# A change to a kernel

A Trainium2 kernel in Tile. Each change is traced through the code before it is run; then its result is given, and at the end why.

## The inputs

From the reference program:

~~~python
D_MODEL = 2048
BATCH = 1
SEQ = 512
DEPTH = 2
D_MIX = D_MODEL
CONV_W = D_MIX // 4
CONV_K = 3
SB_HEADS = 8
SB_HD = 128
SB_W = SB_HEADS * SB_HD
SB_BLOCK = 128
GLA_HEADS = 4
GLA_W = D_MIX - CONV_W - SB_W
GLA_DV = GLA_W // GLA_HEADS
GLA_DK = GLA_DV // 2
GLA_LR = 16
GLA_TAU = 16.0
GLA_CHUNK = 64
EPS = 1e-6
IN_SPLITS = (CONV_W,) * 4 + (SB_W,) * 4 + (GLA_HEADS * GLA_DK,) * 2 + (GLA_W,) * 2 + (GLA_LR,)
N_IN = sum(IN_SPLITS)
kernel_name = "hybrid_conv_stickbreak_gla_parallel"
_drawn_inputs = setup_inputs
def setup_inputs(seed: int = 0) -> dict:
    key = jax.random.key(seed)
    ks = jax.random.split(key, 12)
    f32 = jnp.float32
    n = lambda k, shape: jax.random.normal(k, shape, f32)
    x = n(ks[0], (BATCH, SEQ, D_MODEL))
    norm_g = 1.0 + 0.02 * n(ks[1], (DEPTH, D_MODEL))
    w_in = n(ks[2], (DEPTH, D_MODEL, N_IN)) * D_MODEL ** -0.5
    conv_w = n(ks[3], (DEPTH, CONV_K, CONV_W)) * CONV_K ** -0.5
    conv_b = 0.02 * n(ks[4], (DEPTH, CONV_W))
    sb_qn_g = 1.0 + 0.02 * n(ks[5], (DEPTH, SB_HD))
    sb_kn_g = 1.0 + 0.02 * n(ks[6], (DEPTH, SB_HD))
    gla_w_up = n(ks[7], (DEPTH, GLA_LR, GLA_HEADS * GLA_DK)) * GLA_LR ** -0.5
    gla_b_up = 0.02 * n(ks[8], (DEPTH, GLA_HEADS * GLA_DK))
    gla_on_g = 1.0 + 0.02 * n(ks[9], (DEPTH, GLA_DV))
    w_out = n(ks[10], (DEPTH, D_MIX, D_MODEL)) * (D_MIX ** -0.5) * 0.5
    return {"x": x, "norm_g": norm_g, "w_in": w_in, "conv_w": conv_w, "conv_b": conv_b,
            "sb_qn_g": sb_qn_g, "sb_kn_g": sb_kn_g, "gla_w_up": gla_w_up, "gla_b_up": gla_b_up,
            "gla_on_g": gla_on_g, "w_out": w_out}
def setup_inputs(seed=0):
    import zlib
    import numpy as np
    out = dict(_drawn_inputs(seed))
    spreads = {}
    factors = {'norm_g': 4.135,
     'conv_b': 26.472,
     'sb_qn_g': 35.278,
     'sb_kn_g': 35.661,
     'gla_b_up': 63.602,
     'gla_on_g': 64.0}
    for name, (base, spread) in spreads.items():
        noise = np.random.default_rng([zlib.crc32(name.encode()), seed]).standard_normal(out[name].shape)
        drawn = base * np.exp(spread * noise) if base else spread * noise
        out[name] = __import__('jax').numpy.asarray(drawn.astype(out[name].dtype))
    for name, factor in factors.items():
        out[name] = (out[name] * factor).astype(out[name].dtype)
    return out
~~~

## The kernel

This version passes the check below. Parts that the changes do not touch are left out, as marked.

~~~python
import concourse.bass as bass
import concourse.tile as tile
from concourse import bass_isa, mybir
from concourse._compat import with_exitstack
F32 = mybir.dt.float32
F16 = mybir.dt.float16
BF16 = mybir.dt.bfloat16
I32 = mybir.dt.int32
U8 = mybir.dt.uint8
AF = mybir.ActivationFunctionType
ALU = mybir.AluOpType
AX = mybir.AxisListType
LNEXP = "natural_log_exp_and_others"
PSUM = bass.MemoryType.PSUM
DRAM = bass.MemoryType.DRAM
P = 128
EPS = 1e-6
TAU = 16.0
XBITS = 8.0
RED = bass_isa.ReduceOp
CV_H, CV_B, CV_C, CV_G = 0, 512, 1024, 1536
SB_Q, SB_K, SB_V, SB_G = 2048, 3072, 4096, 5120
GL_Q, GL_K, GL_V, GL_G, GL_LR = 6144, 6400, 6656, 7168, 7680
QUICK = ((3, 4, 6), (3, 4, 5, 6))
CHUNKS = ((((3, 0), (2, 512)), (3, 2)), (((0, 0), (1, 128)), (0, 1)))
@with_exitstack
def hybrid_trunk(ctx, tc, x, norm_g, w_in, conv_w, conv_b, sb_qn_g, sb_kn_g,
                 gla_w_up, gla_b_up, gla_on_g, w_out, out):
    nc = tc.nc
    V, S, G, T = nc.vector, nc.scalar, nc.gpsimd, nc.tensor
    depth, D = norm_g.shape
    seq = x.shape[1]
    KT = D // P
    NT = seq // P
    HK = KT // 2
    GW = 256
    LR = 16
    GX = GW + LR
    NG = D // GW
    const = ctx.enter_context(tc.tile_pool(name="const", bufs=1))
    stage = ctx.enter_context(tc.tile_pool(name="stage", bufs=2))
    wpool = ctx.enter_context(tc.tile_pool(name="wpool", bufs=3))
    big = ctx.enter_context(tc.tile_pool(name="big", bufs=4))
    work = ctx.enter_context(tc.tile_pool(name="work", bufs=2))
    small = ctx.enter_context(tc.tile_pool(name="small", bufs=2))
    psp = ctx.enter_context(tc.tile_pool(name="psp", bufs=3, space=PSUM))
    psz = ctx.enter_context(tc.tile_pool(name="psz", bufs=2, space=PSUM))
    psm = ctx.enter_context(tc.tile_pool(name="psm", bufs=1, space=PSUM))
    dram = ctx.enter_context(tc.tile_pool(name="dram", bufs=1, space=DRAM))
    uid = [0]
    def nm(s):
        uid[0] += 1
        return f"{s}_{uid[0]}"
    def sm(n, tag, bufs=None):
        return small.tile([P, n], F32, tag=tag, name=nm(tag), bufs=bufs)
    def wk(shape, tag, bufs=None, dt=F32):
        return work.tile(shape, dt, tag=tag, name=nm(tag), bufs=bufs)
    def newbig(tag, shape, dt):
        return big.tile(shape, dt, tag="big", name=nm(tag))
    def bank(pool, tag):
        return pool.tile([P, 512], F32, tag=tag, name=nm("ps" + tag))
    def bank2():
        return psz.tile([P, 2, 512], F32, tag="z", name=nm("psz"))
    S.preload_act_table_set(LNEXP)
    xin = x.rearrange("b s d -> (b s) d")
    xs = dram.tile([seq, D], F32, tag="xs", name="xs")
    xt = [newbig("x", [P, 2, D], F32) for _ in range(2)]
    def xload(t):
        nc.sync.dma_start(xt[t // 2][:, t % 2, :], xin[t * P:(t + 1) * P, :])
    grow = wk([4, D // 4], "e")
    nc.sync.dma_start(grow, norm_g[0].rearrange("(r c) -> r c", r=4))
    ngr = const.tile([P, depth, KT], F32, tag="ngr", name="ngr")
    S.dma_start(ngr, norm_g.rearrange("l (p k) -> p l k", k=KT))
    xload(0)
    order = tc.manual_schedule(engines={mybir.EngineType.DVE, mybir.EngineType.Activation})
    order.__enter__()
    ones = const.tile([P, 1], F32, tag="ones", name="ones")
    V.memset(ones, 1.0)
    epst = const.tile([P, 1], F32, tag="epst", name="epst")
# ... lines 80 to 88 left out
    ident = const.tile([P, P], F32, tag="ident", name="ident")
    V.tensor_scalar(ident, colno, pno, None, ALU.is_equal)
    LEV = [64, 32, 16, 8, 4, 2, 1, 0]
    masks = const.tile([P, len(LEV), P], U8, tag="masks", name="masks")
    def make_masks():
        bits = wk([P, 2, P], "e", dt=I32)
        V.tensor_copy(bits[:, 0, :], colno)
        V.tensor_copy(bits[:, 1, :], pno.to_broadcast([P, P]))
        V.tensor_tensor(bits[:, 0, :], bits[:, 0, :], bits[:, 1, :], ALU.bitwise_xor)
        far = bits[:, 1, :].bitcast(F32)
        V.tensor_copy(far, bits[:, 0, :])
        V.tensor_scalar(bits[:, 1, :], bits[:, 1, :], 0x7F800000, None, ALU.bitwise_and)
        for li, h in enumerate(LEV):
            V.tensor_scalar(masks[:, li, :], far, float(h), None, ALU.is_equal)
    avg = const.tile([P, 1], F32, tag="avg", name="avg")
    G.memset(avg, 1.0 / P)
    HT = P // 2
    def gains(l):
        gb = [wk([P, D // 2], "g") for _ in range(2)]
        for h in range(2):
            S.dma_start(gb[h], norm_g[l, h * (D // 2):(h + 1) * (D // 2)].partition_broadcast(P))
        return gb
    NP = depth * (12 + 4 + 1 + 1 + 2 + 1)
# ... lines 112 to 126 left out
    par = const.tile([P, NP], F32, tag="par", name="par")
    def pcol(k, i):
        return par[:, base[k] + i:base[k] + i + 1]
    def allmax(src, n, tag):
        gm = sm(n, tag + "gm")
        G.partition_all_reduce(gm, src, P, RED.absmax)
        return gm
    def pow2(dst, m, lift, tag):
        c = sm(dst.shape[-1], tag + "pc")
        V.tensor_scalar(c, m, 2.0 ** -90, None, ALU.max)
        V.tensor_scalar(c.bitcast(I32), c.bitcast(I32), 0x7F800000, None, ALU.bitwise_and)
        V.tensor_scalar(dst, c, 2.0 ** lift, None, ALU.mult)
    def rsqrt(dst, src, scale, n, tag):
        r0 = sm(n, tag + "r0")
        S.activation(r0, src, AF.Ln, scale=scale, bias=epst)
        S.activation(r0, r0, AF.Exp, scale=-0.5)
        m = sm(n, tag + "rm")
        V.tensor_scalar(m, src, scale, EPS, ALU.mult, ALU.add)
        t = sm(n, tag + "rt")
        V.scalar_tensor_tensor(t, r0, -0.5, r0, ALU.mult, ALU.mult)
        V.tensor_tensor(t, t, m, ALU.mult)
        V.scalar_tensor_tensor(dst, t, 1.5, r0, ALU.add, ALU.mult)
    identb = const.tile([P, P], BF16, tag="identb", name="identb")
# ... lines 150 to 152 left out
    def gain_bits(i):
        S.activation(g3[:, i, :], grow, AF.Copy)
        if i < 2:
            V.tensor_tensor(grow, grow, g3[:, i, :], ALU.subtract)
    gps_ = [bank2(), bank2()]
    def spread(h):
        for a in range(2):
            r = 2 * h + a
            for i in range(3):
                T.matmul(gps_[h][:, a, :], identb[:4, r:r + 1].to_broadcast([4, P]), g3[:, i, :], start=i == 0,
                         stop=i == 2)
    def gain_copy(h):
        gb.append(wk([P, D // 2], "g"))
        S.activation(gb[h], gps_[h].rearrange("p a c -> p (a c)"), AF.Copy)
    xun = const.tile([P, depth], F32, tag="xun", name="xun")
    kg = const.tile([P, depth, P], F32, tag="kg", name="kg")
    zun = const.tile([P, depth], F32, tag="zun", name="zun")
    nzun = const.tile([P, depth], F32, tag="nzun", name="nzun")
    nbu = const.tile([P, depth, 2], F32, tag="nbu", name="nbu")
    onmax = const.tile([P, depth], F32, tag="onmax", name="onmax")
    gmx = sm(depth, "gmx")
    gain_bits(0)
    V.tensor_reduce(gmx, ngr, AX.X, ALU.max, apply_absolute_value=True)
# ... lines 176 to 186 left out
    xsc = const.tile([P, depth], F32, tag="xsc", name="xsc")
# ... lines 188 to 190 left out
    cmask = const.tile([P, P], BF16, tag="cmask", name="cmask")
    V.tensor_scalar(cmask, colno, pno, -1e30, ALU.is_ge, ALU.mult)
    after = const.tile([P, P], BF16, tag="after", name="after")
# ... lines 194 to 199 left out
            V.tensor_reduce(onmax[:, l:l + 1], pcol("on", l), AX.X, ALU.max, apply_absolute_value=True)
# ... lines 201 to 225 left out
        for gi in range(NG):
# ... lines 227 to 232 left out
    def load(i):
        with tc.high_priority():
            load_(i)
    staged, whole, peak, scales = {}, {}, {}, {}
    def junk(n):
        return wk([P, HK * GX], "junk", 1, dt=U8)[:, :n]
    def fetch(i):
        l, src, cols = specs[i]
        staged[i] = st = []
        whole[i] = stage.tile([P, KT, GX], F32, tag="st", name=nm("st"))
# ... lines 243 to 251 left out
    def wmax(i, h):
        n = sum(c[1] for c in specs[i][2])
        if h == 0:
            peak[i] = sm(2, "wm")
        S.activation(junk(HK * n).rearrange("p (k n) -> p k n", k=HK), staged[i][h][:, :, :n], AF.Square,
                     accum_out=peak[i][:, h:h + 1])
    def wscale(i):
# ... lines 259 to 276 left out
        u = sm(1, "wu", bufs=6)
        V.tensor_tensor(u, p2, mixun[l] if src is w_out else xun[:, l:l + 1], ALU.mult)
        loaded[i] = ([], u)
        scales[i] = sc
    def wpeak0(part):
        if part == 0:
            peak[0] = sm(3, "wm0")
        if part < 2:
            ks = slice(0, HK) if part == 0 else slice(HK // 2, HK)
            n = (ks.stop - ks.start) * GW
            S.activation(junk(n).rearrange("p (k n) -> p k n", n=GW), staged[0][part][:, ks, :GW], AF.Square,
                         accum_out=peak[0][:, part:part + 1])
        else:
            V.tensor_reduce(peak[0][:, 2:3], staged[0][1][:, :HK // 2, :GW], AX.XY, ALU.max,
                            apply_absolute_value=True)
    def whi0(h, q, eng):
        if q == 0:
            wh = wpool.tile([P, HK, GX], F16, tag="wh", name=nm("wh"))
            wl = wpool.tile([P, HK, GX], F16, tag="wl", name=nm("wl"))
            loaded[0][0].append((wh, wl))
        wh = loaded[0][0][h][0]
        ks = slice(q * (HK // 2), (q + 1) * (HK // 2))
        if eng is S:
            S.activation(wh[:, ks, :GW], staged[0][h][:, ks, :GW], AF.Copy, scale=scales[0])
        else:
            V.tensor_scalar(wh[:, ks, :GW], staged[0][h][:, ks, :GW], scales[0], None, ALU.mult)
    lasthi = {}
    def whi(i, h):
        n = sum(c[1] for c in specs[i][2])
        wh = wpool.tile([P, HK, GX], F16, tag="wh", name=nm("wh"))
        wl = wpool.tile([P, HK, GX], F16, tag="wl", name=nm("wl"))
        lasthi[i] = S.activation(wh[:, :, :n], staged[i][h][:, :, :n], AF.Copy, scale=scales[i])
        loaded[i][0].append((wh, wl))
    def wlo(i, h):
        n = sum(c[1] for c in specs[i][2])
        wh, wl = loaded[i][0][h]
        V.scalar_tensor_tensor(wl[:, :, :n], staged[i][h][:, :, :n], scales[i], wh[:, :, :n], ALU.mult, ALU.subtract)
    def load_(i):
        with tc.issue_after(lasthi[i - 1].ins):
            for h in range(2):
                wmax(i, h)
        wscale(i)
        if i in quick:
            wsums(i)
            return
        for h in range(2):
            whi(i, h)
            wlo(i, h)
    def wsums(i):
        sc = scales[i]
        b11, b12, b21, b22 = (whole[i][:, r::2, c * P:(c + 1) * P] for r in range(2) for c in range(2))
        room = []
        def split(b):
            if not room:
                if len(loaded[i][0]) < 6:
                    a = [wpool.tile([P, HK, GX], F16, tag=t, name=nm(t)).rearrange("p k c -> p (k c)")
                         for t in ("wh", "wl")]
                    room.extend([p_[:, n * HK * P:(n + 1) * HK * P] for p_ in a] for n in range(2))
                else:
                    room.append([wk([P, HK * P], t, dt=F16) for t in ("e", "ga")])
            h_, l_ = (a.rearrange("p (k c) -> p k c", c=P) for a in room.pop(0))
            hi = S.activation(h_, b, AF.Copy, scale=sc)
            V.scalar_tensor_tensor(l_, b, sc, h_, ALU.mult, ALU.subtract)
            loaded[i][0].append((h_, l_))
            return hi
        split(b11)
        split(b22)
        V.tensor_tensor(b22, b12, b22, ALU.add)
        V.tensor_tensor(b12, b11, b12, ALU.add)
        V.tensor_tensor(b11, b11, b22, ALU.add)
        split(b11)
        lasthi[i] = split(b22)
        split(b21)
        split(b12)
        V.tensor_tensor(b21, b11, b21, ALU.add)
        split(b21)
    def weights():
        i = cursor[0]
        cursor[0] += 1
        if i + 2 < len(specs):
            with tc.high_priority():
                fetch(i + 2)
        if i and i + 1 < len(specs):
            load(i + 1)
        return loaded.pop(i)
    fetch(0)
    for t in range(1, NT):
        xload(t)
    fetch(1)
    for dst, ap in rows:
        nc.sync.dma_start(dst, ap)
    ssq = sm(NT * NG, "ssq").rearrange("p (t g) -> p t g", g=NG)
    xscale = {}
    def xnorm(l, t):
        tot = ssq[:, t, 0:1]
        if l:
            tot = sm(1, "xtot")
            V.tensor_reduce(tot, ssq[:, t, :], AX.X, ALU.add)
        rstd = sm(1, "xrstd")
        rsqrt(rstd, tot, 1.0 / D, 1, "x")
        rs_ = sm(1, "xrs")
        V.tensor_tensor(rs_, rstd, xsc[:, l:l + 1], ALU.mult)
        xscale[t] = rs_
    def xgain(t, h):
        xv = xt[t // 2][:, t % 2, h * (D // 2):(h + 1) * (D // 2)]
        V.scalar_tensor_tensor(xv, xv, xscale[t], gb[h], ALU.mult, ALU.mult)
    xps = {}
    def xhigh(t, h, dst):
        xv = xt[t // 2][:, t % 2, :]
        xps[t, h] = ps = bank2().rearrange("p a (k c) -> p (a k) c", c=P)
        for i in range(HK):
            k = h * HK + i
            T.matmul(ps[:, i, :], xv[:, k * P:(k + 1) * P], ident, start=i % 4 == 0, stop=True, is_transpose=True,
                     skip_group_check=True)
        S.activation(dst[0][:, t, h * HK:(h + 1) * HK, :], ps, AF.Copy)
    def xlow(t, h, dst, on_pe):
        ps = xps.pop((t, h))
        xh, xl = (a[:, t, h * HK:(h + 1) * HK, :] for a in dst)
        if not on_pe:
            V.tensor_tensor(xl, ps, xh, ALU.subtract)
            return
        for i in range(0, HK, 4):
            T.matmul(ps[:, i:i + 4, :], negi, xh[:, i:i + 4, :], start=False, stop=True, skip_group_check=True)
        S.activation(xl, ps, AF.Copy)
    def xprep(l, t, dst):
        xnorm(l, t)
        for h in range(2):
            xgain(t, h)
            if t >= NT // 2:
                xhigh(t, h, dst)
                xlow(t, h, dst, False)
                continue
            xv = xt[t // 2][:, t % 2, h * (D // 2):(h + 1) * (D // 2)]
            parts = wk([P, 2, D // 2], *((("raw", 1), ("qp", 1))[h] if t else ("th", 2)), F16)
            S.activation(parts[:, 0], xv, AF.Copy)
            V.tensor_tensor(parts[:, 1], xv, parts[:, 0], ALU.subtract)
            for i in range(2):
                nc.sync.dma_start_transpose(dst[i][:, t, h * HK:(h + 1) * HK, :], parts[:, i])
    def halves(tag):
        return [newbig(tag, [P, NT, KT, P], F16) for _ in range(2)]
    mix = halves("x")
    def xsquare(t):
        S.activation(junk(D), xt[t // 2][:, t % 2, :], AF.Square, accum_out=ssq[:, t, 0:1])
# ... lines 420 to 445 left out
    xsquare(2)
    xlow(1, 0, mix, False)
    xlow(1, 1, mix, False)
    xnorm(0, 2)
    xgain(2, 0)
# ... lines 451 to 457 left out
    xgain(3, 1)
    xlow(2, 0, mix, False)
    xlow(2, 1, mix, False)
    wmax(1, 1)
    wscale(1)
    xhigh(3, 0, mix)
    xhigh(3, 1, mix)
    whi(1, 0)
    xlow(3, 0, mix, False)
    xlow(3, 1, mix, False)
    wlo(1, 0)
    whi(1, 1)
    wlo(1, 1)
    make_masks()
    order.__exit__(None, None, None)
    for l in range(depth):
        last = l == depth - 1
        xh, xl = mix
        def project_cols():
            w, u = weights()
            ps = [bank(psp, "p") for _ in range(2)]
            for h in range(2):
                wh, wl = w[h]
                for c, o in enumerate(ps):
                    cs = slice(c * P, (c + 1) * P)
                    for kk in range(HK):
                        k = h * HK + kk
                        st_ = (h == 0 and kk == 0)
                        en = (h == 1 and kk == HK - 1)
                        T.matmul(o, wh[:, kk, cs], xh[:, :, k, :], start=st_, stop=False)
                        T.matmul(o, wh[:, kk, cs], xl[:, :, k, :], start=False, stop=False)
                        T.matmul(o, wl[:, kk, cs], xh[:, :, k, :], start=False, stop=en)
            return ps, u
        def tok_mm(o, ah, al, w, t, k, n, st_, en):
            wh, wl = w[k // HK]
            kk = k % HK
            T.matmul(o, ah[:, t, k, :], wh[:, kk, :n], start=st_, stop=False, skip_group_check=True)
            T.matmul(o, ah[:, t, k, :], wl[:, kk, :n], start=False, stop=False, skip_group_check=True)
            T.matmul(o, al[:, t, k, :], wh[:, kk, :n], start=False, stop=en, skip_group_check=True)
        def project_toks(ah, al, late=()):
            w, u = weights()
            ps = [bank(psp, "p") for _ in range(2)]
            rounds = [[k for k in range(h * HK, (h + 1) * HK) if k not in late] for h in range(2)] + [list(late)]
            lastk = [q for q in rounds if q][-1][-1]
            for ks in rounds:
                for t in range(NT):
                    o = ps[t // 2][:, (t % 2) * GW:(t % 2 + 1) * GW]
                    for k in ks:
                        tok_mm(o, ah, al, w, t, k, GW, k == 0 and t % 2 == 0, k == lastk)
            return ps, u
        def msums():
            parts = [[wk([P, 2, HK, P], tag, bufs, F16) for _ in range(2)] for tag, bufs in
                     (("zw", None), ("v", None), ("th", 2))]
            parts.append([wk([P, 2, HK, P], tag, 1, F16) for tag in ("raw", "qp")])
            if last:
                room = [newbig("x", [P, 4, HK, P], F32)[:, n] for _ in range(2) for n in range(3)]
            for t in range(2):
                (h11, h12), (h21, h22), (l11, l12), (l21, l22) = (
                    (a[:, q, 0::2, :], a[:, q, 1::2, :]) for a in mix for q in (t, t + 2))
                def put(n, a):
                    hi, lo = (p_[:, t] for p_ in parts[n])
                    S.activation(hi, a, AF.Copy)
                    V.tensor_tensor(lo, a, hi, ALU.subtract)
                if last:
                    e, g, f = room[3 * t:3 * t + 3]
                else:
                    e, g, f = (wk([P, HK, P], tag) for tag in ("g", "g", "kT"))
                V.tensor_tensor(e, h21, h22, ALU.subtract)
                V.tensor_tensor(f, l21, l22, ALU.subtract)
                V.tensor_tensor(e, e, f, ALU.add)
                V.tensor_tensor(g, h11, e, ALU.subtract)
                V.tensor_tensor(g, g, l11, ALU.add)
                put(0, g)
                put(1, e)
                V.tensor_tensor(e, h12, g, ALU.subtract)
                V.tensor_tensor(e, e, l12, ALU.add)
                put(2, e)
                V.tensor_tensor(g, g, h22, ALU.subtract)
                V.tensor_tensor(g, g, l22, ALU.subtract)
                put(3, g)
            return parts
        def project_quick(sums):
            (w11, w22, wT2, wT3, w21, wt1, wT4), u = weights()
            (pa, pd), (pb, pf) = ([bk[:, n * GW:(n + 1) * GW] for n in range(2)]
                                  for bk in [bank(psp, "p") for _ in range(2)])
            a11, a12, a22 = ([a[:, 2 * r:2 * r + 2, c::2, :] for a in mix] for r, c in ((0, 0), (0, 1), (1, 1)))
            s_, a21_22, a12_s, a11_21 = sums
            def prod(o, w, a, start, stop=False):
                for t in range(2):
                    for kk in range(HK):
                        for i, (p_, q_) in enumerate(((0, 0), (0, 1), (1, 0))):
                            T.matmul(o[:, t * P:(t + 1) * P], a[p_][:, t, kk, :], w[q_][:, kk, :],
                                     start=start and t == kk == i == 0, stop=stop and kk == HK - 1 and i == 2,
                                     skip_group_check=True)
            def half(a, r, c):
                return y[:, 2 * r:2 * r + 2, c * P:(c + 1) * P], a.rearrange("p (t c) -> p t c", c=P)
            y = wk([P, NT, GW], "g")
            tmp = wk([P, 4, GW], "g")
            p1, v_, d7, u_ = (tmp[:, n, :] for n in range(4))
            prod(pa, w11, a11, True)
            S.activation(p1, pa, AF.Copy)
            prod(pf, w22, a12_s, True)
            prod(pb, wT2, s_, False)
            V.tensor_tensor(v_, pb, p1, ALU.subtract)
            prod(pd, wT3, a11_21, False)
            S.activation(d7, pd, AF.Copy)
            prod(pa, w21, a12, False)
            o, a = half(pa, 0, 0)
            S.activation(o, a, AF.Copy)
            prod(pb, wt1, a21_22, False, True)
            V.tensor_tensor(u_, pb, p1, ALU.subtract)
            o, a = half(pf, 0, 1)
            V.tensor_tensor(o, a, half(u_, 0, 1)[1], ALU.add)
            o, a = half(u_, 1, 1)
            V.tensor_tensor(o, a, half(d7, 1, 1)[1], ALU.subtract)
            yield 0, y[:, :2, :].rearrange("p a c -> p (a c)"), u
            prod(pd, wT4, a22, False, True)
            o, a = half(pd, 1, 0)
            V.tensor_tensor(o, a, half(v_, 1, 0)[1], ALU.subtract)
            yield 2, y[:, 2:, :].rearrange("p a c -> p (a c)"), u
        def project_by_token(ah, al, n):
            w, u = weights()
            ps = []
            for t in range(NT):
                o = bank(psp, "p")
                for i, (a_, part) in enumerate(((ah, 0), (al, 0), (ah, 1))):
                    for k in range(KT):
                        T.matmul(o[:, :n], a_[:, t, k, :], w[k // HK][part][:, k % HK, :n],
                                 start=i == 0 and k == 0, stop=i == 2 and k == KT - 1)
                ps.append(o)
                yield t, o, u
        def gate(ps, u, mx=None):
            g = wk([P, 2, seq], "g")
            for c in range(2):
                y = g[:, c, :]
                S.activation(y, ps[c], AF.Copy, scale=u)
                a = wk([P, seq], "ga")
                S.activation(a, y, AF.Abs)
                S.activation(a, a, AF.Exp, scale=-1.0)
                S.activation(a, a, AF.Ln, bias=1.0)
                V.scalar_tensor_tensor(a, y, 0.0, a, ALU.min, ALU.subtract)
                S.activation(a, a, AF.Exp)
                V.tensor_tensor(y, y, a, ALU.mult)
            if mx is not None:
                V.tensor_reduce(mx, g, AX.XY, ALU.max, apply_absolute_value=True)
            return g
        mix = halves("m")
        mh, ml = mix
        spare = [[mh[:, t, 4:12, :].rearrange("p k c -> p (k c)")[:, n * seq:(n + 1) * seq] for n in range(2)]
                 for t in range(NT)]
        src16, tgt16 = spare[:2], [[a.rearrange("p (t h c) -> p t h c", t=NT, h=2) for a in b] for b in spare[2:]]
        att16 = [ml[:, t, 4:12, :].rearrange("p k c -> p (k c)").rearrange("p (t h c) -> p t h c", t=NT, h=2)
                 for t in range(2)]
        for a in mh, ml:
            G.memset(a[:, :, 4:12, :], 0.0)
        pmix = sm(8, "pmix")
        split, common = set(), []
        def mixscale(j, m, tag, top=11.0):
            pow2(pmix[:, j:j + 1], m, -top, tag)
            s_ = sm(1, tag + "smix")
            V.reciprocal(s_, pmix[:, j:j + 1])
            return s_
        def mixsplit(k, y, s_, t0=0):
            y3 = y.rearrange("p (t c) -> p t c", c=P)
            ts_ = slice(t0, t0 + y3.shape[1])
            s_ = common[0] if common else s_
            split.add(k)
            S.activation(mh[:, ts_, k, :], y3, AF.Copy, scale=s_)
            V.scalar_tensor_tensor(ml[:, ts_, k, :], y3, s_, mh[:, ts_, k, :], ALU.mult, ALU.subtract)
        gv = [wk([P, 2, NT, GW], "v", dt=F16) for _ in range(2)]
        gu = sm(2, "gu")
        def split_v(v, t, o):
            S.activation(v[:, 0, t, :], o, AF.Copy, scale=2.0 ** -14)
            V.scalar_tensor_tensor(v[:, 1, t, :], o, 2.0 ** -14, v[:, 0, t, :], ALU.mult, ALU.subtract)
        for t, o, u in project_by_token(xh, xl, GW):
# ... lines 633 to 692 left out
        for p in range(2):
# ... lines 694 to 698 left out
            gsc.append(mixscale(6 + p, m, "g"))
        def split_src(e, dst, b):
            hi, lo = (dst(a) for a in src16[b])
            S.activation(hi, e, AF.Copy)
            V.tensor_tensor(lo, e, hi, ALU.subtract)
        def split_tgt(e, b):
            for hh in range(2):
                hs = slice(hh * HT, (hh + 1) * HT)
                eh = e[hs].rearrange("p (g c) -> p g c", c=HT)
                hi, lo = (a[hs, :, hh, :] for a in tgt16[b])
                S.activation(hi, eh, AF.Copy)
                V.tensor_tensor(lo, eh, hi, ALU.subtract)
        def mm3(o, sb, ss, tb, g0, g1):
            for i, (a, b) in enumerate(((0, 0), (0, 1), (1, 0))):
                T.matmul(o, src16[sb][a][:, ss], tgt16[tb][b][:, g0:g1].rearrange("p g h c -> p (g h c)"),
                         start=i == 0, stop=i == 2)
        tsl = [slice(t * P, (t + 1) * P) for t in range(NT)]
        for p in range(2):
# ... lines 717 to 722 left out
                def sides(a):
                    a4 = a.rearrange("p (b s j) -> p b s j", s=2, j=h)
                    return a4[:, :, 0, :], a4[:, :, 1, :]
# ... lines 726 to 759 left out
            for two, bias in ((0, (nT[:, p, 0:1], None, nT[:, p, 2:3], None)),
# ... lines 761 to 763 left out
                for t in range(NT):
                    tgt = int(t >= 2 if two else t % 2)
                    et = e[:, tgt, n[tgt] * P:(n[tgt] + 1) * P]
                    n[tgt] += 1
                    S.activation(et, Pp[:, tsl[t]], AF.Exp, scale=(-1.0 if tgt else 1.0) / TAU,
                                 bias=bias[t] if bias[t] is not None else 0.0)
                    V.scalar_tensor_tensor(et, et, 1.0, (q_ if tgt else k_)[:, tsl[t]], ALU.min, ALU.mult)
                split_src(e[:, 0, :], lambda a: a[:, :256], two)
                split_tgt(e[:, 1, :], two)
            for i in range(NT):
                S.activation(att16[0][:, i], attd[:, i], AF.Copy, scale=2.0 ** -21)
                V.scalar_tensor_tensor(att16[1][:, i], attd[:, i], 2.0 ** -21, att16[0][:, i], ALU.mult, ALU.subtract)
            ax = [wk([P, 2, 512], tag, dt=F16) for tag in ("za", "za", "e")]
# ... lines 777 to 782 left out
            for a, o in zip(ax, (aps[:, 0], aps[:, 1], aps2[:, 0])):
                S.activation(a[:, 0], o, AF.Copy, scale=2.0 ** -21)
                V.scalar_tensor_tensor(a[:, 1], o, 2.0 ** -21, a[:, 0], ALU.mult, ALU.subtract)
            ops2 = bank2()
            for hh in range(2):
                ops_ = ops2[:, hh, :]
                seqmm = [(tsl[t], t, [a[:, t, hh, :] for a in att16]) for t in range(NT)]
                for t, cs, a, g0, g1 in ((0, tsl[1], ax[0], 0, 2), (2, tsl[3], ax[0], 2, 4),
                                         (0, slice(256, 512), ax[1], 0, 4), (1, slice(256, 512), ax[2], 0, 4)):
                    seqmm.append((cs, t, [a[:, i].rearrange("p (g h c) -> p g h c", h=2, c=HT)[:, g0:g1, hh, :]
                                          for i in range(2)]))
                for i, (cs, t, a) in enumerate(seqmm):
                    for n, (vi, ai) in enumerate(((0, 0), (0, 1), (1, 0))):
                        T.matmul(ops_[:, cs], gv[p][:, vi, t, hh * P:(hh + 1) * P], a[ai], start=i == n == 0,
                                 stop=i == len(seqmm) - 1 and n == 2, skip_group_check=True)
            for hh in range(2):
                ops_ = ops2[:, hh, :]
# ... lines 800 to 803 left out
                ms = bank(psm, "m")
                T.matmul(ms, avg.to_broadcast([P, P]), sq, start=True, stop=True)
                r_ = wk([P, seq], "e")
                S.activation(r_, ms, AF.Ln, bias=epst)
                S.activation(r_, r_, AF.Exp, scale=-0.5)
                V.tensor_tensor(sq, r_, r_, ALU.mult)
                V.scalar_tensor_tensor(sq, ms, EPS, sq, ALU.add, ALU.mult)
                V.tensor_scalar(sq, sq, -0.5, 1.5, ALU.mult, ALU.add)
                V.tensor_tensor(r_, r_, sq, ALU.mult)
                V.tensor_tensor(o_, o_, r_, ALU.mult)
                V.scalar_tensor_tensor(o_, o_, pcol("on", l), gg[p][:, hh, :], ALU.mult, ALU.mult)
                mixsplit(12 + 2 * p + hh, o_, gsc[p])
        def weight_ratio():
            pmx = allmax(pmix, 8, "r")
            V.tensor_reduce(pmx[:, 0:1], pmx, AX.X, ALU.max)
            mixun[l] = pmx[:, 0:1]
            rp = sm(1, "rpm")
            V.reciprocal(rp, mixun[l])
            rt_ = sm(8, "ratio")
            V.tensor_scalar(rt_, pmix, rp, None, ALU.mult)
            for j in [j for j in range(8) if 2 * j in split]:
                ks = slice(2 * j, 2 * j + 1 + (2 * j + 1 in split))
                for m in mh, ml:
                    V.tensor_scalar(m[:, :, ks, :], m[:, :, ks, :], rt_[:, j:j + 1], None, ALU.mult)
            common.append(rp)
        def conv_in(j, then=lambda: None):
            ps, u = project_cols()
            hb = wk([P, 2, seq], "qT")
            for c in range(2):
                S.activation(hb[:, c, :], ps[c], AF.Copy, scale=u)
            then()
            ps, u = project_cols()
            uc = wk([P, 2, seq], "raw", 1) if j else wk([P, 2, seq], "zw")
            for c in range(2):
                V.scalar_tensor_tensor(uc[:, c, :], ps[c], u, hb[:, c, :], ALU.mult, ALU.mult)
            y = wk([P, 2, seq], "kT")
            for c in range(2):
                ch = 2 * j + c
                def w_(i):
                    return pcol("cw", (l * 3 + i) * 4 + ch)
                V.tensor_scalar(y[:, c, :], uc[:, c, :], w_(2), pcol("cb", l * 4 + ch), ALU.mult, ALU.add)
                for d in (1, 2):
                    V.scalar_tensor_tensor(y[:, c, d:], uc[:, c, :seq - d], w_(2 - d), y[:, c, d:], ALU.mult, ALU.add)
            then()
            return y
        def conv_out(j, y, then=lambda: None):
# ... lines 850 to 853 left out
            def limit(m):
                V.tensor_reduce(m, y, AX.XY, ALU.max, apply_absolute_value=True)
                return m
            then()
            if j:
                V.tensor_scalar(bound[:, 1:2], limit(bound[:, 0:1]), loaded[cursor[0]][1], 2.0 ** 29, ALU.mult, ALU.mult)
                s_ = mixscale(j, bound[:, 1:2], "c", 12.0)
                weight_ratio()
            ps, u = project_cols()
            for c in range(2):
                V.scalar_tensor_tensor(y[:, c, :], ps[c], u, y[:, c, :], ALU.mult, ALU.mult)
            if not j:
                s_ = mixscale(j, limit(bound[:, 0:1]), "c")
            for c in range(2):
                mixsplit(2 * j + c, y[:, c, :], s_)
        conv_out(0, conv_in(0))
        later = []
        def go():
            if later:
                later.pop(0)()
        def attend(j, qT, kT, vh, vl, vu, g, s_):
            th = [None, None]
            def scores(hh):
                th[hh] = wk([P, 2, 10, P], "th", 2, F16)
                for n, (qtiles, _) in enumerate(CHUNKS):
                    zw = sum((t + 1) * P for t, _ in qtiles)
                    z = bank2().rearrange("p a c -> p (a c)")
                    for t, o in qtiles:
                        for i, (a_, b_) in enumerate(((0, 0), (0, 1), (1, 0))):
                            T.matmul(z[:, o:o + (t + 1) * P], qT[:, a_, t, hh, :], kT[:, b_, :t + 1, hh, :],
                                     start=i == 0 and o % 512 == 0, stop=i == 2, skip_group_check=True)
                    a = wk([P, 896], "za")
                    parts = a.bitcast(F16)
                    a = a[:, :zw]
                    zs = zun[:, l:l + 1]
                    S.activation(a, z[:, :zw], AF.Abs, scale=zs)
                    S.activation(a, a, AF.Exp, scale=-1.0)
                    S.activation(a, a, AF.Ln, bias=1.0)
                    w = wk([P, zw], "zw")
                    S.activation(w, z[:, :zw], AF.Relu, scale=nzun[:, l:l + 1])
                    V.scalar_tensor_tensor(w, w, -1.0, a, ALU.mult, ALU.subtract)
                    V.scalar_tensor_tensor(a, z[:, :zw], zs, w, ALU.mult, ALU.subtract)
# ... lines 896 to 910 left out
            def values(hh):
# ... lines 912 to 927 left out
                for n, (_, cols) in enumerate(CHUNKS):
                    q0 = min(cols)
                    a = op[:, 2 * n:2 * n + 2, :]
                    V.scalar_tensor_tensor(y[:, q0:q0 + 2, :], a[:, ::-1, :] if cols[0] > cols[1] else a, vu[:, 1:2],
                                           g[:, hh, q0 * P:(q0 + 2) * P].rearrange("p (t c) -> p t c", c=P),
                                           ALU.mult, ALU.mult)
                mixsplit(4 + 2 * j + hh, y.rearrange("p t c -> p (t c)"), s_)
            later.extend((lambda: scores(0), lambda: scores(1), lambda: values(0), lambda: values(1)))
        for j in range(4):
            bm = sm(2, "bm")
            ps, u = project_toks(xh, xl)
            vhl = wk([P, 2, NT, GW], "v", dt=F16)
            vh, vl = vhl[:, 0], vhl[:, 1]
            for b in range(2):
                bs = slice(2 * b, 2 * b + 2)
                v3 = ps[b].rearrange("p (a c) -> p a c", a=2)
                S.activation(vh[:, bs, :], v3, AF.Copy, scale=2.0 ** -14)
                V.scalar_tensor_tensor(vl[:, bs, :], v3, 2.0 ** -14, vh[:, bs, :], ALU.mult, ALU.subtract)
            V.tensor_reduce(bm[:, 0:1], vh, AX.XY, ALU.max, apply_absolute_value=True)
            vu = sm(2, "vu")
            V.tensor_scalar(vu[:, 0:1], u, 2.0 ** 14, None, ALU.mult)
# ... lines 949 to 954 left out
            V.scalar_tensor_tensor(m, gm, vu[:, 0:1], bm[:, 1:2], ALU.mult, ALU.mult)
            s_ = mixscale(2 + j, m, "b")
            go()
            qkT = []
            for gain in (None, kg[:, l, :]):
                ps, u = project_toks(xh, xl)
                sq = sm(8, "qs")
                raw = wk([P, NT, GW], "raw", 1)
                for b in range(2):
                    rb = raw[:, 2 * b:2 * b + 2, :]
                    S.activation(rb, ps[b].rearrange("p (a c) -> p a c", a=2), AF.Copy)
                    e = wk([P, 2 * GW], "e")
                    S.activation(e, rb.rearrange("p a c -> p (a c)"), AF.Square)
# ... lines 968 to 973 left out
                if gain is None:
                    r8 = raw.rearrange("p a (h c) -> p (a h) c", c=P)
                    V.tensor_tensor(r8, r8, rs.rearrange("p (a o) -> p a o", o=1).to_broadcast([P, 8, P]), ALU.mult)
                else:
                    for t in range(NT):
                        for hh in range(2):
                            rp = raw[:, t, hh * P:(hh + 1) * P]
                            V.scalar_tensor_tensor(rp, rp, rs[:, 2 * t + hh:2 * t + hh + 1], gain, ALU.mult, ALU.mult)
                top = 2.0 ** 10 if gain is None else 1.0
                parts = wk([P, 2, NT * GW], "qp", 1, F16)
                S.activation(parts[:, 0], raw.rearrange("p t c -> p (t c)"), AF.Copy, scale=top)
                V.scalar_tensor_tensor(parts[:, 1], raw.rearrange("p t c -> p (t c)"), top, parts[:, 0],
                                       ALU.mult, ALU.subtract)
                nT_ = wk([P, 2, NT, 2, P], "kT" if qkT else "qT", dt=F16)
                for i in range(2):
                    nc.sync.dma_start_transpose(nT_[:, i].rearrange("p t h c -> p (t h) c"), parts[:, i])
                qkT.append(nT_)
                go()
            attend(j, *qkT, vh, vl, vu, g, s_)
        conv_out(1, conv_in(1, go), go)
        while later:
            go()
        if not last:
            xt = [newbig("x", [P, 2, D], F32) for _ in range(2)]
            ssq = sm(NT * NG, "ssq").rearrange("p (t g) -> p t g", g=NG)
        res_src = xin if l == 0 else xs
        def finish(gi, t, n, ps, u, rt, ot):
            cs = slice(gi * GW, (gi + 1) * GW)
            dst = ot[:, t:t + n, :] if last else xt[t // 2][:, t % 2:t % 2 + n, cs]
            V.scalar_tensor_tensor(dst, ps.rearrange("p (a c) -> p a c", c=GW)[:, :n, :], u, rt[:, t:t + n, :],
                                   ALU.mult, ALU.add)
            to = out[0] if last else xs
            nc.sync.dma_start(to[t * P:(t + n) * P, cs].rearrange("(t p) c -> p t c", p=P), dst)
            if not last:
                for i in range(n):
                    S.activation(junk(GW), dst[:, i, :], AF.Square, accum_out=ssq[:, t + i, gi:gi + 1])
        for gi in range(NG):
            rt = wk([P, NT, GW], "qT")
            S.dma_start(rt, res_src[:, gi * GW:(gi + 1) * GW].rearrange("(t p) c -> p t c", p=P))
            ot = wk([P, NT, GW], "kT") if last else None
            if gi == 1:
                sums = msums()
            if gi in QUICK[l]:
                for t, o, u in project_quick(sums):
                    finish(gi, t, 2, o, u, rt, ot)
                if gi == max(QUICK[l]) and not last:
                    gb = gains(l + 1)
            elif gi == NG - 1:
                for t, o, u in project_by_token(mh, ml, GW):
                    finish(gi, t, 1, o[:, :GW], u, rt, ot)
                    if not last:
                        with tc.high_priority():
                            xprep(l + 1, t, mix)
            else:
                ps, u = project_toks(mh, ml, (11, 2, 3) if gi < 2 else ())
                for b in range(2):
                    finish(gi, 2 * b, 2, ps[b], u, rt, ot)
_INS = ["x", "norm_g", "w_in", "conv_w", "conv_b", "sb_qn_g", "sb_kn_g",
        "gla_w_up", "gla_b_up", "gla_on_g", "w_out"]
_OUTS = [((1, 512, 2048), "float32")]
def kernel(**inputs):
    import numpy as _np
    import concourse.bacc as _bacc
    import concourse.tile as _tile
    from concourse import mybir as _mybir
    from concourse.bass_utils import run_bass_kernel_spmd as _run
    nc = _bacc.Bacc("TRN2", target_bir_lowering=False, num_devices=1)
    arrays, args = {}, []
    for name in _INS:
        a = _np.ascontiguousarray(inputs[name])
        arrays[f"in_{name}_dram"] = a
        args.append(nc.dram_tensor(f"in_{name}_dram", a.shape, _mybir.dt.from_np(a.dtype), kind="ExternalInput").ap())
    for i, (shape, dtype) in enumerate(_OUTS):
        dt = _mybir.dt.from_np(_np.dtype(dtype))
        args.append(nc.dram_tensor(f"out_{i}_dram", shape, dt, kind="ExternalOutput").ap())
    with _tile.TileContext(nc, schedule_with_timeline_sim=True) as tc:
        hybrid_trunk(tc, *args)
    r = _run(nc, [arrays], core_ids=[0])
    got = tuple(r.results[0][f"out_{i}_dram"] for i in range(len(_OUTS)))
    return got[0]
~~~

## The check

Each version is built for the chip and then run in the instruction-level simulator with its race detector on. The run must end, and the outputs must be finite and agree with the reference within bounds. A version can fail by a data race, a semaphore race, a deadlock, NaN or inf, wrong values, a read of memory that it has not written, or a refusal by the build. The simulator fills memory that was never written with NaN and refuses most reads of bytes that still belong to an earlier tile. Tile gives a tile its slot at its first write; tiles of one tag take their slots in the order in which the code first writes them, while other ready work may be reordered; a deadlock over slots is found when the kernel is built. The race detector takes semaphore waits and drains, with what follows from them, as order. Queue order serves between TensorE's matmuls and transposes, except in the row-tile case below; on another engine it does not order a compute instruction's write after an earlier compute instruction's read, whatever the distance. It also counts as data races, when nothing orders them, two engines on one PSUM bank and 32-partition quadrant, reads included; two matmuls from different row tiles of one tiling mode into one bank and quadrant; and two Pool instructions in which different Q7 cores both read or both write the same 16 partitions, the cores being counted from each operand's start partition. A wait on an engine's compute instruction covers its earlier compute instructions. Most reads of SBUF or PSUM bytes last written under another tensor's name are refused, padding included.

## Change 1, to the kernel above

~~~diff
--- before.py
+++ after.py
@@ -22,6 +22,7 @@
 SB_Q, SB_K, SB_V, SB_G = 2048, 3072, 4096, 5120
 GL_Q, GL_K, GL_V, GL_G, GL_LR = 6144, 6400, 6656, 7168, 7680
 QUICK = ((3, 4, 6), (3, 4, 5, 6))
+AHEAD = (8, 17, 21)
 CHUNKS = ((((3, 0), (2, 512)), (3, 2)), (((0, 0), (1, 128)), (0, 1)))
 @with_exitstack
 def hybrid_trunk(ctx, tc, x, norm_g, w_in, conv_w, conv_b, sb_qn_g, sb_kn_g,
@@ -340,16 +341,16 @@
             loaded[i][0].append((h_, l_))
             return hi
         split(b11)
+        V.tensor_tensor(b11, b11, b12, ALU.add)
+        V.tensor_tensor(b12, b12, b22, ALU.add)
+        split(b12)
+        V.tensor_tensor(b12, b11, b22, ALU.add)
+        split(b12)
+        lasthi[i] = split(b22)
+        V.tensor_tensor(b22, b12, b21, ALU.add)
+        split(b21)
+        split(b11)
         split(b22)
-        V.tensor_tensor(b22, b12, b22, ALU.add)
-        V.tensor_tensor(b12, b11, b12, ALU.add)
-        V.tensor_tensor(b11, b11, b22, ALU.add)
-        split(b11)
-        lasthi[i] = split(b22)
-        split(b21)
-        split(b12)
-        V.tensor_tensor(b21, b11, b21, ALU.add)
-        split(b21)
     def weights():
         i = cursor[0]
         cursor[0] += 1
@@ -509,35 +510,36 @@
             parts = [[wk([P, 2, HK, P], tag, bufs, F16) for _ in range(2)] for tag, bufs in
                      (("zw", None), ("v", None), ("th", 2))]
             parts.append([wk([P, 2, HK, P], tag, 1, F16) for tag in ("raw", "qp")])
+            def do(f, *a):
+                steps.append(f(*a))
             if last:
-                room = [newbig("x", [P, 4, HK, P], F32)[:, n] for _ in range(2) for n in range(3)]
+                room = [a[:, n] for a in [newbig("x", [P, 4, HK, P], F32) for _ in range(2)] for n in range(3)]
             for t in range(2):
                 (h11, h12), (h21, h22), (l11, l12), (l21, l22) = (
                     (a[:, q, 0::2, :], a[:, q, 1::2, :]) for a in mix for q in (t, t + 2))
                 def put(n, a):
                     hi, lo = (p_[:, t] for p_ in parts[n])
                     S.activation(hi, a, AF.Copy)
-                    V.tensor_tensor(lo, a, hi, ALU.subtract)
+                    do(V.tensor_tensor, lo, a, hi, ALU.subtract)
                 if last:
                     e, g, f = room[3 * t:3 * t + 3]
                 else:
                     e, g, f = (wk([P, HK, P], tag) for tag in ("g", "g", "kT"))
-                V.tensor_tensor(e, h21, h22, ALU.subtract)
-                V.tensor_tensor(f, l21, l22, ALU.subtract)
-                V.tensor_tensor(e, e, f, ALU.add)
-                V.tensor_tensor(g, h11, e, ALU.subtract)
-                V.tensor_tensor(g, g, l11, ALU.add)
+                do(V.tensor_tensor, f, h22, l22, ALU.add)
+                do(V.tensor_tensor, e, h21, f, ALU.subtract)
+                do(V.tensor_tensor, e, e, l21, ALU.add)
+                do(V.tensor_tensor, g, h11, e, ALU.subtract)
+                do(V.tensor_tensor, g, g, l11, ALU.add)
                 put(0, g)
+                do(V.tensor_tensor, f, g, f, ALU.subtract)
+                put(3, f)
                 put(1, e)
-                V.tensor_tensor(e, h12, g, ALU.subtract)
-                V.tensor_tensor(e, e, l12, ALU.add)
+                do(V.tensor_tensor, e, h12, g, ALU.subtract)
+                do(V.tensor_tensor, e, e, l12, ALU.add)
                 put(2, e)
-                V.tensor_tensor(g, g, h22, ALU.subtract)
-                V.tensor_tensor(g, g, l22, ALU.subtract)
-                put(3, g)
             return parts
         def project_quick(sums):
-            (w11, w22, wT2, wT3, w21, wt1, wT4), u = weights()
+            (w11, wT3, wT2, w22, w21, wt1, wT4), u = weights()
             (pa, pd), (pb, pf) = ([bk[:, n * GW:(n + 1) * GW] for n in range(2)]
                                   for bk in [bank(psp, "p") for _ in range(2)])
             a11, a12, a22 = ([a[:, 2 * r:2 * r + 2, c::2, :] for a in mix] for r, c in ((0, 0), (0, 1), (1, 1)))
@@ -556,11 +558,11 @@
             p1, v_, d7, u_ = (tmp[:, n, :] for n in range(4))
             prod(pa, w11, a11, True)
             S.activation(p1, pa, AF.Copy)
-            prod(pf, w22, a12_s, True)
-            prod(pb, wT2, s_, False)
-            V.tensor_tensor(v_, pb, p1, ALU.subtract)
             prod(pd, wT3, a11_21, False)
             S.activation(d7, pd, AF.Copy)
+            prod(pb, wT2, s_, True)
+            V.tensor_tensor(v_, pb, p1, ALU.subtract)
+            prod(pf, w22, a12_s, False)
             prod(pa, w21, a12, False)
             o, a = half(pa, 0, 0)
             S.activation(o, a, AF.Copy)
@@ -823,8 +825,8 @@
             V.tensor_scalar(rt_, pmix, rp, None, ALU.mult)
             for j in [j for j in range(8) if 2 * j in split]:
                 ks = slice(2 * j, 2 * j + 1 + (2 * j + 1 in split))
-                for m in mh, ml:
-                    V.tensor_scalar(m[:, :, ks, :], m[:, :, ks, :], rt_[:, j:j + 1], None, ALU.mult)
+                S.activation(mh[:, :, ks, :], mh[:, :, ks, :], AF.Copy, scale=rt_[:, j:j + 1])
+                V.tensor_scalar(ml[:, :, ks, :], ml[:, :, ks, :], rt_[:, j:j + 1], None, ALU.mult)
             common.append(rp)
         def conv_in(j, then=lambda: None):
             ps, u = project_cols()
@@ -997,11 +999,16 @@
             xt = [newbig("x", [P, 2, D], F32) for _ in range(2)]
             ssq = sm(NT * NG, "ssq").rearrange("p (t g) -> p t g", g=NG)
         res_src = xin if l == 0 else xs
+        steps, out_ = [], {}
+        def order(a, b):
+            tc.add_manual_dep(a.ins, b.ins.name, mybir.DependencyInfo(
+                mybir.DependencyClass.NoSync, mybir.DependencyReason.DATA), reason="order")
         def finish(gi, t, n, ps, u, rt, ot):
             cs = slice(gi * GW, (gi + 1) * GW)
             dst = ot[:, t:t + n, :] if last else xt[t // 2][:, t % 2:t % 2 + n, cs]
-            V.scalar_tensor_tensor(dst, ps.rearrange("p (a c) -> p a c", c=GW)[:, :n, :], u, rt[:, t:t + n, :],
-                                   ALU.mult, ALU.add)
+            out_.setdefault(gi, []).append(
+                V.scalar_tensor_tensor(dst, ps.rearrange("p (a c) -> p a c", c=GW)[:, :n, :], u, rt[:, t:t + n, :],
+                                       ALU.mult, ALU.add))
             to = out[0] if last else xs
             nc.sync.dma_start(to[t * P:(t + n) * P, cs].rearrange("(t p) c -> p t c", p=P), dst)
             if not last:
@@ -1013,6 +1020,12 @@
             ot = wk([P, NT, GW], "kT") if last else None
             if gi == 1:
                 sums = msums()
+                for a in steps[AHEAD[0]:]:
+                    order(a, out_[0][1])
+            if gi == 2:
+                for n in range(2):
+                    for a in steps[AHEAD[1 + n]:]:
+                        order(a, out_[1][n])
             if gi in QUICK[l]:
                 for t, o, u in project_quick(sums):
                     finish(gi, t, 2, o, u, rt, ot)
@@ -1025,7 +1038,7 @@
                         with tc.high_priority():
                             xprep(l + 1, t, mix)
             else:
-                ps, u = project_toks(mh, ml, (11, 2, 3) if gi < 2 else ())
+                ps, u = project_toks(mh, ml, (11, 2, 3) if not gi else ())
                 for b in range(2):
                     finish(gi, 2 * b, 2, ps[b], u, rt, ot)
 _INS = ["x", "norm_g", "w_in", "conv_w", "conv_b", "sb_qn_g", "sb_kn_g",
~~~

### Trace

1. The hunks in order.
- `AHEAD = (8, 17, 21)`: indices into `steps`.
- `wsums`: the sums and splits on `whole[i]` (tag `st`) are reordered; rooms in tags `wh`, `wl`, `e`, `ga`.
- `msums`: `do` records VectorE instructions; `room` is 2 `big` tiles instead of 6; the sums on `e`, `g`, `f` are reordered.
- `project_quick`: new unpack order, new product order; `start=True` moves from `pf` to `pb` (second `psp` bank).
- `weight_ratio`: the `mh` rescale moves to ScalarE.
- `steps`, `out_`, `order`; `finish` records its VectorE instruction.
- NoSync edges at `gi == 1` and `gi == 2`.
- `late` only at `gi == 0`.

2. Do the seven weight operands keep their values and names? With B the staged blocks, the old code gave wT2 = B11+B12+B22, wT3 = B12+B22, wt1 = B11+B12, wT4 = wT2+B21. The new sequence:
- split B11;
- `b11` = B11+B12, `b12` = B12+B22, split: wT3;
- `b12 = b11 + b22` = B11+B12+B22 (`b22` is still unmodified), split: wT2;
- split B22, then `b22 = b12 + b21`;
- split B21; split `b11`: wt1; split `b22`: wT4.

The appended order is w11, wT3, wT2, w22, w21, wt1, wT4, which is exactly the new unpack line. Each overwrite of a block follows the split or sum that read it, and Tile tracks that write-after-read on `whole[i]`. `lasthi[i]` is again the fourth split. The room count stays at three `wh`/`wl` pairs (splits 1 to 6) plus one `e`/`ga` pair. `fetch` and `wscale` are partly left out.

3. Do the activation sums match? Write A = h + l. `f` = A22; `e` = h21 − f + l21 = A21−A22; `g` = A11 − e. `put(0, g)` stores that. `f = g - f` gives g − A22 for `put(3, f)`, the old `g - h22 - l22`. `put(1, e)` comes before `e` is overwritten with h12 − g + l12, and `g` is no longer modified, so `put(2, e)` holds A12 − g. Only float32 rounding order differs. `f` is written before its first read.

4. Are there slots for three live temporaries? `f`, `e` and `g` now live together.
- Layer 0: `e`, `g` take both `g` slots; `f` takes `kT` (2 slots). `ot` is None there, and the conv `y` and the last `nT_` are released by reads that precede the output loop. At t = 1 `f` takes the other `kT` slot, while `e`, `g` follow the releases at step 9 and step 11 of t = 0.
- Last layer: `big` has 4 slots; `mh`, `ml` hold two. The two room tiles (4·8·128·4 = 16 KiB per partition, the size of `[P, 2, D]` float32) take the slots of `xh`, `xl` after the last `project_cols`. `room[0:3]` are slices 0 to 2 of the first tile, `room[3:6]` of the second. Slice 3 is never read.

Demand fits in both layers.

5. Do the written-bits still give overwrite on each first matmul? The Trainium skill, PSUM — Partial Sum Buffer, states that `first_mm` clears the bits of the whole bank on the written quadrants, and that a later matmul without it overwrites where the bit is clear; it warns against a second `first_mm` in a bank with an open group.
- Bank one: `pa` (columns 0 to 255) starts at t = kk = i = 0; `pa` t = 1 and `pd` (256 to 511) find clear bits and overwrite. `w21` then adds onto `pa`, `wT4` onto `pd`.
- Bank two: `prod(pb, wT2, s_, True)` is now its first matmul; `prod(pf, w22, a12_s, False)` overwrites columns 256 to 511; `wt1` adds onto `pb`.

Each bank gets one start, on its first matmul. The reads keep their place in the sums: `d7` is copied before `wT4` is added, and `v_ = pb - p1` before `wt1`. The reads of `pa` and `pb` now sit directly before TensorE writes to the other half of the same bank; both halves belong to one tile, and Tile serializes same-bank pairs of two engines within a tensor.

6. Is the ScalarE rescale legal and ordered? `mh[:, :, ks, :]` is float16 in SBUF, shape [128, 4, 1 or 2, 128], read and written at identical addresses. `scale=rt_[:, j:j + 1]` is a [128, 1] float32 pointer operand, which the Trainium skill, ScalarE: Activation LUTs, lists as allowed; Copy is in every table set, so no table load is added. `rt_` is written by `V.tensor_scalar(rt_, pmix, rp, ...)` just before, and it is a ratio of `pow2` results, hence a power of two. Its ScalarE neighbours, the `mixsplit` copies, write other `k` rows or are tracked on `mh`. Nothing here breaks.

7. Do the new names resolve? `steps` is bound in the layer loop before `msums()` runs at `gi == 1`. `order` rebinds a name whose last use, `order.__exit__`, lies before the loop. `do` calls per t: 5, put0, `f`, put3, put1, 2, put2 = 12, so 24 in all; slices from 8, 17 and 21 are non-empty. `gi` 0 and 1 are in neither `QUICK` tuple, so each calls `finish` twice and `out_[0][1]`, `out_[1][0]`, `out_[1][1]` exist when indexed.

8. Can the edges close a cycle? Read as `issue_after` describes its edges, `steps[8:]` follow `out_[0][1]`, `steps[17:]` follow `out_[1][0]`, `steps[21:]` follow `out_[1][1]`. The last two point at instructions traced after the steps. What `out_[1][n]` needs:
- matmuls on `mh`, `ml`, which `msums` only reads;
- weights for `gi == 1`, loaded during `gi == 0`;
- `psp` banks: 3 slots, the second needing a release by a `finish` of `gi == 0`;
- `rt` (`qT`), and `ot` (`kT`, last layer only, where `msums` uses `big`) or `xt`.

None of these uses `g`, `zw`, `v`, `th`, `raw`, `qp` or the room tiles. The first consumers of the steps are the products and the `g` tiles of `gi == 3`. In the opposite reading the steps need only `mix`, the slots of step 4 and those of `zw`, `v`, `th`, `raw` and `qp`, none held by a `finish`. Both ends are on VectorE, and the edges add to the data waits and remove none. No cycle forms either way.

9. `late=()` at `gi == 1`: rounds are k 0 to 7, k 8 to 15 and empty; `lastk` = 15; start at k = 0 for t = 0 and 2, one per bank. All 16 rows are summed, and reads of rows 11, 2, 3 wait on their `mixsplit` writers through `mh`, `ml`.

10. Weighing. The algebra, the PSUM flags and the slot counts hold, and no fault is certain on any schedule. The riskiest new item is `order(a, out_[1][n])` onto later-traced instructions, closed by step 8: `finish` of `gi == 1` reads nothing and takes no slot that the late steps produce or hold. The riskiest access is `pf` without start, closed by `prod(pb, wT2, s_, True)`. The forecast is a pass, with a build deadlock or refusal as the residual risk.

Verdict before the run: it passes the check (chance of passing: 85 in 100).

### Result

The version passed the check.

## Why change 1 passed

A near version deadlocked:

~~~text
DeadlockException: Deadlock detected!
Tile x_1919_17453 (needed by I-17461, InstTensorTensor from kernel.py::514) is waiting for a slot of tag 'big' of pool 'big' (bufs=4); all of that tag's slots are held by m_1099_10112, m_1100_10113, x_1918_17452, x_1920_17454.
Tile wh_1971_17983 (needed by I-17985, InstActivation from kernel.py::339) is waiting for a slot of tag 'wh' of pool 'wpool' (bufs=3); all of that tag's slots are held by wh_1950_17737, wh_1952_17746, wh_1954_17753.
Tile qT_2006_18761 (needed by I-18762, InstDMACopy from kernel.py::1019) is waiting for a slot of tag 'qT' of pool 'work' (bufs=2); all of that tag's slots are held by qT_1960_17961, qT_1983_18361.
[cut]
~~~

From that version to this one:

~~~diff
--- before.py
+++ after.py
@@ -514,5 +514,5 @@
                 steps.append(f(*a))
             if last:
-                room = [newbig("x", [P, 4, HK, P], F32)[:, n] for _ in range(2) for n in range(3)]
+                room = [a[:, n] for a in [newbig("x", [P, 4, HK, P], F32) for _ in range(2)] for n in range(3)]
             for t in range(2):
                 (h11, h12), (h21, h22), (l11, l12), (l21, l22) = (
~~~

The tightest place is the `big` tag in the last layer's `msums`: 4 slots, two held by `mh` and `ml` until the output projection ends. The reordered sums keep three temporaries live: `e = h21 - f` needs `f` and `e`, `g = h11 - e` needs `g`, and `f` and `e` are read again after `g` (`f = g - f`, `put(1, e)`). The new `room` line makes 2 tiles and slices each three times, so `e`, `g`, `f` of one t share one slot, and the demand is 2 + 2 = 4.

The near version kept `newbig(...)[:, n]` inside the inner loop: 6 tiles. `e`, `g`, `f` are created in that order, matching `x_1918_17452`, `x_1919_17453`, `x_1920_17454`. The message shows `x_1919_17453` (likely `g`) waiting while two `m` tiles and the other two `x` tiles hold all 4 slots; neither can be released before `g` is written. The `wh` and `qT` waits likely follow from it.

The old line stood in the passing kernel, where the first `f` had its last read in `V.tensor_tensor(e, e, f, ALU.add)`, before `g` was first written. The rule, from the code and the message: tiles live at once in a tag must not exceed `bufs`. The chip: not run.

The trace in hindsight. Step 4 decided it: it noted that `f`, `e` and `g` now live together and counted 2 room tiles beside `mh`, `ml` in 4 `big` slots. It did not say that the old 6-tile line would deadlock under the new order, which the near version shows. Recounts hold: 12 `do` calls per t, 24 in all; 16 KiB per room tile; `lastk` 15. The result settles the residual doubt of steps 8 and 10: the NoSync edges build without a cycle. Step 2 rested on the partly left-out `fetch` and `wscale`; step 8 guessed the edge direction and covered both readings.

To carry over. When a reordering of sums lengthens a temporary's life, recount the tiles live at once in its tag against `bufs`, including long-lived holders of that tag. Check whether a comprehension allocates one tile per slice or slices a shared tile.
